# A change to a kernel

A Trainium2 kernel in Tile. Each change is traced through the code before it is run; then its result is given, and at the end why.

## The reference

~~~python
import numpy as np
def setup_inputs():
    batch, seq, dim = 32, 1024, 2048
    return {
        "grad_output": np.random.randn(batch, seq, dim).astype(np.float32),
    }
def reference(grad_output: np.ndarray) -> np.ndarray:
    return np.sum(grad_output, axis=(0, 1)).astype(np.float32)
import numpy as _np_drawn
_drawn = setup_inputs
def setup_inputs():
    _np_drawn.random.seed(23049383)
    return _drawn()
~~~

## The kernel

This version passes the check below.

~~~python
from contextlib import ExitStack
import concourse.bass as bass
import concourse.tile as tile
from concourse import mybir
from concourse._compat import with_exitstack
P = 128
X = 128
ROWS = 8
RING = 3
FOLDS = (3, 3, 3)
PAIR = 2
SINGLE = (2, 1)
PLACES = (0, 3, 8, 11, 6, 13, 14)
N = 512
PART = (256, 128, 128)
@with_exitstack
def kernel_body(
    ctx: ExitStack,
    tc: tile.TileContext,
    grad_output: bass.AP,
    out: bass.AP,
):
    nc = tc.nc
    fp32 = mybir.dt.float32
    D = out.shape[-1]
    flat = grad_output.rearrange("b s d -> (b s) d")
    R = flat.shape[0]
    G = P // 4
    W = ROWS * D
    tail_rows = sum(FOLDS) + PAIR + sum(SINGLE) + 1
    n_bulk = R // P // ROWS - (1 + tail_rows) // ROWS
    c1 = 2 * N
    ends = [c1]
    for c in PART:
        ends.append(ends[-1] + 2 * c)
    assert R % (P * ROWS) == 0 and tail_rows == 2 * ROWS - 1 and n_bulk % RING == 0
    assert D == ends[-1] and PART[1] == PART[2] == X and PART[0] % X == 0
    add = mybir.AluOpType.add
    def sb(name, cols):
        return nc.alloc_sbuf_tensor(name, [P, cols], fp32).ap()
    def ps(name, banks=1):
        return nc.alloc_psum_tensor(name, [P, banks * N], fp32).ap()
    ring = sb("ring", RING * W)
    sumrow = sb("sumrow", D)
    ones = sb("ones", P)
    zero = sb("zero", N)
    warm = sb("warm", 8)
    res1 = ring[:, (n_bulk - 1) % RING * W :][:, :N]
    res = ring[:, (n_bulk - 1) % RING * W + N :][:, : D - c1]
    acc1, acc2, two = ps("acc1"), ps("acc2"), ps("two", 2)
    acc3, acc4 = two[:, :N], two[:, N:]
    sem = nc.alloc_semaphore
    full = [sem(f"full{s}") for s in range(RING)]
    fold_in = [sem(f"fold_in{k}") for k in range(len(FOLDS))]
    pair_in, paired = sem("pair_in"), sem("paired")
    summed, moved = sem("summed"), sem("moved")
    single_in = [sem(f"single_in{k}") for k in range(len(SINGLE))]
    part_in = [sem(f"part_in{k}") for k in range(4)]
    part_done = [sem(f"part_done{k}") for k in range(4)]
    left_res, right_res = sem("left_res"), sem("right_res")
    cons, folded, free, taken = sem("cons"), sem("folded"), sem("free"), sem("taken")
    stored, warm_in, first_in = sem("stored"), sem("warm_in"), sem("first_in")
    def wait(engine, semaphore, value):
        engine.wait_ge(semaphore, value).then_inc(semaphore, -value)
    def slot(s, r0, r1):
        return ring[:, s * W + r0 * D : s * W + r1 * D]
    row = 0
    def load(dst, m, semaphore):
        nonlocal row
        src = flat[row : row + m * P]
        row += m * P
        if m > 1:
            src = src.rearrange("(p m) d -> p (m d)", p=P)
        return nc.sync.dma_start(out=dst, in_=src).then_inc(semaphore, 16)
    tc.no_tile_sem_insts.add(load(sumrow[:], 1, first_in).ins.name)
    for i in range(RING):
        tc.no_tile_sem_insts.add(load(slot(i, 0, ROWS), ROWS, full[i]).ins.name)
    tc.close()
    tc.compile()
    for i in range(RING, n_bulk):
        nc.sync.wait_ge(free, i - RING + 2)
        load(slot(i % RING, 0, ROWS), ROWS, full[i % RING])
    sizes = FOLDS + (PAIR,) + SINGLE
    tail = []
    for k, semaphore in enumerate(fold_in + [pair_in] + single_in):
        s, q = divmod(PLACES[k], ROWS)
        if q == 0:
            nc.sync.wait_ge(free, n_bulk - RING + 2 + s)
        s = (n_bulk + s) % RING
        assert q + sizes[k] <= ROWS
        load(slot(s, q, q + sizes[k]), sizes[k], semaphore)
        tail.append(slot(s, q, q + sizes[k]))
    s, q = divmod(PLACES[-1], ROWS)
    last = slot((n_bulk + s) % RING, q, q + 1)
    for semaphore, c0, c in zip(part_in, [0] + ends, ends):
        nc.sync.dma_start(out=last[:, c0:c], in_=flat[row:, c0:c]).then_inc(semaphore, 16)
    wait(nc.sync, free, 1 + n_bulk)
    nc.vector.memset(ones[:], 1.0).then_inc(warm_in, 1)
    nc.vector.memset(zero[:], 0.0).then_inc(cons, 1)
    def fold(rows, m):
        while m > 2:
            h = m // 2
            nc.vector.tensor_tensor(
                out=rows[:, : h * D], in0=rows[:, : h * D],
                in1=rows[:, (m - h) * D : m * D], op=add,
            )
            nc.vector.drain()
            m -= h
        wait(nc.vector, taken, 1)
        nc.vector.tensor_tensor(
            out=sumrow[:], in0=rows[:, :D], in1=rows[:, D : 2 * D], op=add
        ).then_inc(folded, 1)
    wait(nc.vector, first_in, 16)
    nc.vector.sem_inc(folded, 1)
    with nc.vector.Fori(0, n_bulk // RING):
        for s in range(RING):
            wait(nc.vector, full[s], 16)
            fold(slot(s, 0, ROWS), ROWS)
    for k, rows in enumerate(tail[: len(FOLDS)]):
        wait(nc.vector, fold_in[k], 16)
        fold(rows, FOLDS[k])
    pair = tail[len(FOLDS)]
    wait(nc.vector, pair_in, 16)
    nc.vector.tensor_tensor(
        out=pair[:, :D], in0=pair[:, :D], in1=pair[:, D:], op=add
    ).then_inc(paired, 1)
    wait(nc.vector, taken, 1)
    wait(nc.tensor, cons, 1)
    for sums, m in (acc1, P), (acc2, 2 * G):
        nc.tensor.matmul(
            sums[:m, :], lhsT=ones[:, :m], rhs=zero[:, :], start=True, stop=False,
            skip_group_check=True,
        )
    def matmul(sums, g, rhs, stop=False):
        return nc.tensor.matmul(
            sums[g * G : (g + 1) * G, :], lhsT=ones[:, :G], rhs=rhs, start=False,
            stop=stop, tile_position=(0, g * G), skip_group_check=True,
        )
    def sum_row(row):
        for h in range(2):
            matmul(acc1, 2 + h, row[:, h * N : (h + 1) * N])
        halves = row[:, c1:].rearrange("p (k h x) -> p h k x", h=2, x=X)
        for h in range(2):
            ins = matmul(acc2, h, halves[:, h, :, :])
        return ins
    def filler(sums):
        nc.tensor.matmul(
            sums[:, :], lhsT=ones[:], rhs=zero[:], start=True, stop=False,
            skip_group_check=True,
        )
    with nc.tensor.Fori(0, 1 + n_bulk):
        wait(nc.tensor, folded, 1)
        nc.tensor.sem_inc(free, 1)
        sum_row(sumrow).then_inc(taken, 1)
    with nc.tensor.Fori(0, len(FOLDS)):
        for sums in acc3, acc4, acc3:
            filler(sums)
        wait(nc.tensor, folded, 1)
        sum_row(sumrow).then_inc(taken, 1)
    wait(nc.tensor, single_in[0], 16)
    for q in range(SINGLE[0]):
        sum_row(tail[-2][:, q * D : (q + 1) * D])
    wait(nc.tensor, paired, 1)
    sum_row(pair[:, :D])
    wait(nc.tensor, single_in[1], 16)
    sum_row(tail[-1]).then_inc(summed, 1)
    wait(nc.tensor, part_in[0], 16)
    for h in range(2):
        ins = matmul(acc1, 2 + h, last[:, h * N : (h + 1) * N], stop=True)
    ins.then_inc(part_done[0], 1)
    wait(nc.tensor, moved, 1)
    halves = last[:, c1:].rearrange("p (k h x) -> p h k x", h=2, x=X)
    k0 = 0
    for k, sums in enumerate((acc2, acc3, acc4)):
        k1 = k0 + PART[k] // X
        wait(nc.tensor, part_in[1 + k], 16)
        for h in range(2):
            ins = matmul(sums[:, : PART[k]], h, halves[:, h, k0:k1, :], stop=True)
        ins.then_inc(part_done[1 + k], 2)
        k0 = k1
    wait(nc.scalar, warm_in, 1)
    nc.scalar.copy(out=warm[:], in_=ones[:, :8])
    wait(nc.scalar, summed, 1)
    nc.scalar.copy(
        out=two.rearrange("p (k x) -> p k x", k=2)[: 2 * G, :, :X],
        in_=acc2[: 2 * G, PART[0] :].rearrange("p (k x) -> p k x", k=2),
    ).then_inc(moved, 1)
    wait(nc.scalar, part_done[0], 1)
    nc.scalar.copy(out=res1[2 * G :, :], in_=acc1[2 * G :, :]).then_inc(left_res, 1)
    halves = res[:1, :].rearrange("p (k h x) -> p h k x", h=2, x=X)
    k0 = 0
    for k, sums in enumerate((acc2, acc3, acc4)):
        k1 = k0 + PART[k] // X
        for h, (engine, copy) in enumerate(
            ((nc.vector, nc.vector.tensor_copy), (nc.scalar, nc.scalar.copy))
        ):
            wait(engine, part_done[1 + k], 1)
            copy(
                out=halves[:, h, k0:k1, :],
                in_=sums[h * G : h * G + 1, : PART[k]].rearrange("p (k x) -> p k x", x=X),
            ).then_inc(right_res, 1)
        k0 = k1
    wait(nc.sync, left_res, 1)
    nc.sync.dma_start(
        out=out[:c1].rearrange("(g x) -> g x", x=N), in_=res1[2 * G :: G, :]
    ).then_inc(stored, 16)
    wait(nc.sync, right_res, 6)
    nc.sync.dma_start(
        out=out[c1:].rearrange("(g x) -> g x", g=1), in_=res[:1, :]
    ).then_inc(stored, 16)
    wait(nc.sync, stored, 32)
_INS = ['grad_output']
_OUTS = [((2048,), 'float32')]
def kernel(**inputs):
    import numpy as _np
    import concourse.bacc as _bacc
    import concourse.tile as _tile
    from concourse import mybir as _mybir
    from concourse.bass_utils import run_bass_kernel_spmd as _run
    nc = _bacc.Bacc("TRN2", target_bir_lowering=False, num_devices=1)
    arrays, args = {}, []
    for name in _INS:
        a = _np.ascontiguousarray(inputs[name])
        if a.dtype.kind in "iu":
            a = a.astype(_np.int64)
        arrays[f"in_{name}_dram"] = a
        args.append(nc.dram_tensor(f"in_{name}_dram", a.shape, _mybir.dt.from_np(a.dtype), kind="ExternalInput").ap())
    for i, (shape, dtype) in enumerate(_OUTS):
        dt = _mybir.dt.from_np(_np.dtype(dtype))
        args.append(nc.dram_tensor(f"out_{i}_dram", shape, dt, kind="ExternalOutput").ap())
    with _tile.TileContext(nc) as tc:
        kernel_body(tc, *args)
    r = _run(nc, [arrays], core_ids=[0])
    got = tuple(r.results[0][f"out_{i}_dram"] for i in range(len(_OUTS)))
    return got[0]
~~~

## The check

Each version is built for the chip and then run in the instruction-level simulator with its race detector on. The run must end, and the outputs must be finite and agree with the reference within bounds. A version can fail by a data race, a semaphore race, a deadlock, NaN or inf, wrong values, a read of memory that it has not written, or a refusal by the build. The simulator fills memory that was never written with NaN and refuses most reads of bytes that still belong to an earlier tile. Tile gives a tile its slot at its first write; tiles of one tag take their slots in the order in which the code first writes them, while other ready work may be reordered; a deadlock over slots is found when the kernel is built. The race detector takes semaphore waits and drains, with what follows from them, as order. Queue order serves between TensorE's matmuls and transposes, except in the row-tile case below; on another engine it does not order a compute instruction's write after an earlier compute instruction's read, whatever the distance. It also counts as data races, when nothing orders them, two engines on one PSUM bank and 32-partition quadrant, reads included; two matmuls from different row tiles of one tiling mode into one bank and quadrant; and two Pool instructions in which different Q7 cores both read or both write the same 16 partitions, the cores being counted from each operand's start partition. A wait on an engine's compute instruction covers its earlier compute instructions. Most reads of SBUF or PSUM bytes last written under another tensor's name are refused, padding included.

## Change 1, to the kernel above

~~~diff
--- before.py
+++ after.py
@@ -167,7 +167,7 @@
     wait(nc.tensor, part_in[0], 16)
     for h in range(2):
         ins = matmul(acc1, 2 + h, last[:, h * N : (h + 1) * N], stop=True)
-    ins.then_inc(part_done[0], 1)
+    ins.then_inc(part_done[0], 2)
     wait(nc.tensor, moved, 1)
     halves = last[:, c1:].rearrange("p (k h x) -> p h k x", h=2, x=X)
     k0 = 0
@@ -186,7 +186,10 @@
         in_=acc2[: 2 * G, PART[0] :].rearrange("p (k x) -> p k x", k=2),
     ).then_inc(moved, 1)
     wait(nc.scalar, part_done[0], 1)
-    nc.scalar.copy(out=res1[2 * G :, :], in_=acc1[2 * G :, :]).then_inc(left_res, 1)
+    c = N - X
+    nc.scalar.copy(out=res1[2 * G :, :c], in_=acc1[2 * G :, :c]).then_inc(left_res, 1)
+    wait(nc.vector, part_done[0], 1)
+    nc.vector.tensor_copy(out=res1[2 * G :, c:], in_=acc1[2 * G :, c:]).then_inc(left_res, 1)
     halves = res[:1, :].rearrange("p (k h x) -> p h k x", h=2, x=X)
     k0 = 0
     for k, sums in enumerate((acc2, acc3, acc4)):
@@ -200,7 +203,7 @@
                 in_=sums[h * G : h * G + 1, : PART[k]].rearrange("p (k x) -> p k x", x=X),
             ).then_inc(right_res, 1)
         k0 = k1
-    wait(nc.sync, left_res, 1)
+    wait(nc.sync, left_res, 2)
     nc.sync.dma_start(
         out=out[:c1].rearrange("(g x) -> g x", x=N), in_=res1[2 * G :: G, :]
     ).then_inc(stored, 16)
~~~

### Trace

1. Hunks in order.
 - Hunk 1: `ins.then_inc(part_done[0], 2)` replaces an increment of 1; semaphore `part_done[0]`.
 - Hunk 2: the ScalarE copy of acc1 partitions 64..127 shrinks to columns 0..383 (`c = N - X` = 384). A new VectorE wait on `part_done[0]` and a `tensor_copy` of columns 384..511 follow; each copy increments `left_res` by 1. Buffers: PSUM tensor acc1 (one bank, quadrants 2 and 3) and `res1` in `ring`.
 - Hunk 3: the sync wait on `left_res` goes from 1 to 2.

2. Semaphore `part_done[0]`. `wait` is `engine.wait_ge(semaphore, value).then_inc(semaphore, -value)`. The last acc1 matmul makes it 2; ScalarE waits for 1 and subtracts 1, VectorE does the same. From 2, either order gives 1 and then 0, so neither waiter starves. Could the two decrements race with the other's wait? The single increment is the only one and precedes both; after the first decrement the value is 1, still enough for the second. The kept code has this shape in `ins.then_inc(part_done[1 + k], 2)`, met by a VectorE and a ScalarE wait of 1 each. The counts balance.

3. Semaphore `left_res`. Two increments of 1, from ScalarE and VectorE, and one wait of 2: the wait passes only when both have arrived. Just as `wait(nc.sync, right_res, 6)` collects three from each engine, no partial value satisfies it. The store therefore follows both copies.

4. Operands. `acc1[2 * G :, c:]` with G = 32 is partitions 64..127, columns 384..511, fp32 from PSUM. VectorE may read PSUM, and there is one tensor input. Output `res1[64:, 384:512]` is SBUF fp32, shape [64, 128]. Both start at partition 64. Legal. `c` was earlier the loop variable over `PART` and `ends`; the later code uses `PART[k]`, `c1`, `k0` and not `c`, so the rebinding affects nothing.

5. PSUM access. What orders the ScalarE copy of acc1 columns 0..383 against the VectorE copy of columns 384..511? Both read the same 2 KiB bank, quadrants 2 and 3. ScalarE: `wait(nc.scalar, part_done[0], 1)` then its copy. VectorE: `wait(nc.vector, part_done[0], 1)` then its copy. Both are released by the same matmul increment of 2. ScalarE increments `left_res`, on which only sync waits; VectorE increments `left_res` too. No wait by one engine on the other's copy exists. The Trainium skill's page "PSUM — Partial Sum Buffer" states that a ScalarE read with a VectorE read on one bank and quadrant collides, disjoint columns included. The column split is therefore no protection.

6. Could an earlier order close it indirectly? VectorE's last work before is `fold` and the pair add, ending with `wait(nc.vector, taken, 1)`, long before `part_done[0]`. ScalarE's earlier item is the acc2 copy after `summed`, incrementing `moved`, on which the tensor engine waits after issuing the acc1 matmuls. `moved` precedes ScalarE's acc1 copy, so it says nothing about that copy. The next VectorE step, `part_done[1]`, comes after the new copy. Nothing orders the pair.

7. The kept pattern compared: for `part_done[1 + k]` VectorE reads `sums[0:1]` and ScalarE `sums[32:33]`, that is h = 0 and h = 1, quadrants 0 and 1. Those are different quadrants of a bank, which may be accessed together. The new pair instead spans quadrants 2 and 3 on both sides.

8. SBUF side. `res1` sits in slot (n_bulk − 1) % 3. Rows of 128 partitions give R / P = 256; 256/8 = 32 minus 16/8 = 2 gives n_bulk = 30, so slot 2, columns 0..511 of its first row. The tail places: index 14 is s = 1, so tail slots are 0 and 1 and slot 2 holds the last bulk tile. Its final reader is a VectorE fold, finished before `folded`, on which the tensor engine waited before the matmuls leading to `part_done[0]`. The new write is ordered after it. The two copies write disjoint columns, and the store reads columns 0..511, all written.

9. Weighing. Semaphore counts, operands, values and the output region hold. Left standing is the simultaneous release of ScalarE and VectorE onto acc1's one bank, quadrants 2 and 3, with no order between them; it holds on every schedule as far as ordering goes. The forecast is a data race, of the PSUM bank kind, on the acc1 evacuation.

Verdict before the run: it fails with a data race (chance of passing: 4 in 100).

### Result

The version failed with a data race.

~~~text
PsumBankConflict: PSUM bank conflict (core 0): DVE READ(acc1) and the earlier Activation READ(acc1) both use PSUM bank 0, partitions 64-95, and nothing orders them: the earlier instruction is Activation instruction #3 and engine DVE is only synchronized with Activation instructions through #0.
Prior Instruction I-272 : ACT TensorCopy out=[dt.float32@ring_set+3178496:[[49152, 64], [1, 384]]] in=[dt.float32@acc1_set+32768:[[512, 64], [1, 384]]]  update:S[left_res]++1
Current Instruction I-274 : DVE TensorCopy out=[dt.float32@ring_set+3178880:[[49152, 64], [1, 128]]] in=[dt.float32@acc1_set+33152:[[512, 64], [1, 128]]]  update:S[left_res]++1
~~~

## Trying a fix

Step 5 found it: I-272 reads columns 0..383 and I-274 columns 384..511 of acc1, both in bank 0, reported at partitions 64-95. The column split is the fault. Splitting by quadrant, 64..95 against 96..127, keeps both engines copying without an order between them.

~~~diff
--- before.py
+++ after.py
@@ -187,8 +187,7 @@
     ).then_inc(moved, 1)
     wait(nc.scalar, part_done[0], 1)
-    c = N - X
-    nc.scalar.copy(out=res1[2 * G :, :c], in_=acc1[2 * G :, :c]).then_inc(left_res, 1)
+    nc.scalar.copy(out=res1[2 * G : 3 * G, :], in_=acc1[2 * G : 3 * G, :]).then_inc(left_res, 1)
     wait(nc.vector, part_done[0], 1)
-    nc.vector.tensor_copy(out=res1[2 * G :, c:], in_=acc1[2 * G :, c:]).then_inc(left_res, 1)
+    nc.vector.tensor_copy(out=res1[3 * G :, :], in_=acc1[3 * G :, :]).then_inc(left_res, 1)
     halves = res[:1, :].rearrange("p (k h x) -> p h k x", h=2, x=X)
     k0 = 0
~~~

ScalarE now reads only quadrant 2 and VectorE only quadrant 3, so their accesses may overlap. Each copies all 512 columns, and the store still takes rows 64 and 96, both covered. The counts of 2 on `part_done[0]` and `left_res` stay balanced. The remaining risk is a fault hidden in the paired decrements, but `part_done[1 + k]` already uses that form, so a pass is very likely. Chance of passing: 95 in 100.

The patched version passed the check.

The run confirms that the quadrant split removes the bank conflict and that the counts of 2 on `part_done[0]` and `left_res` balance; the patched version was not run on a chip. It cures the fault without adding an order between the two copies, which stay free to overlap. It gives up the division at column 384: each engine now copies 32 partitions by 512 columns.

## Why change 1 failed

The PSUM page gives the deciding rule: two engines must not use one bank and 32-partition quadrant at once, reads included. Before the change, ScalarE alone read `acc1`, after `wait(nc.scalar, part_done[0], 1)`, so no second reader existed.

A chip is harmed if the reads overlap: the page reports `PSUM_COLLISION` (status 1004) and mostly wrong data for colliding readers. Whether these two short copies overlap on a chip was not run.

The trace in hindsight. The forecast was right, and step 5 decided it. Step 6 ruled out an indirect order, and the message agrees. Step 7 correctly told apart the kept copies of `sums`, whose single rows lie in quadrants 0 and 1; the patched version uses the same separation in quadrants 2 and 3. Recounted for step 8: 256 rows per partition, 15 tail rows, `n_bulk` 30, result in slot 2, tail in slots 0 and 1. The failing run stopped at the bank conflict; the patched version keeps the semaphore counts of steps 2 and 3, and its pass bears them out.

To carry over. When two of TensorE, ScalarE and VectorE access PSUM, check that their accesses, reads included, lie in different banks or 32-partition quadrants, or that a chain of waits orders one after the other; disjoint columns of one bank do not separate them, and a shared producer semaphore does not order its two waiters against each other.
